# A change to a kernel

A Trainium2 kernel in raw Bass. Each change is traced through the code before it is run; then its result is given, and at the end why.

## The inputs

From the reference program:

~~~python
D_MODEL = 1024
BATCH = 1
SEQ = 512
DEPTH = 2
DEC_BATCH = 8
DEC_SEQ = 4
PAST_LEN = 512
PAGE_SIZE = 128
MIX_WIDTH = D_MODEL
W_A = MIX_WIDTH // 4
W_B = MIX_WIDTH // 4
W_C = MIX_WIDTH // 4
W_D = MIX_WIDTH - W_A - W_B - W_C
A_HEADS = 4
A_HEAD_DIM = W_A // A_HEADS
ROT_DIM = A_HEAD_DIM // 4
ROPE_THETA = 500000.0
IDX_HEADS = 4
IDX_DIM = 32
IDX_ROT_DIM = IDX_DIM // 4
TOPK_MAX = 256
Q_BLOCK = 128
B_HEAD = 64
B_HEADS = W_B // B_HEAD
DECAY_LORA = 32
AAA_LORA = 32
GATE_LORA = 64
B_PROJ = 3 * W_B + DECAY_LORA + AAA_LORA + GATE_LORA
LNX_EPS = 64e-5
C_CONV = 3
D_HEADS = 4
D_BLOCK = W_D // D_HEADS
D_CONV = 4
LRU_C = 8.0
N_EXPERTS = 16
N_GROUPS = 4
EXPERTS_PER_GROUP = N_EXPERTS // N_GROUPS
TOP_K_EXPERTS = 2
D_EXPERT = 256
LN_EPS = 1e-5
DEEPNORM_ALPHA = (2 * DEPTH) ** 0.25
DEEPNORM_BETA = (8 * DEPTH) ** -0.25
A_Q = 0
A_K = A_Q + W_A
A_V = A_K + W_A
A_QI = A_V + W_A
A_KI = A_QI + IDX_HEADS * IDX_DIM
A_WI = A_KI + IDX_DIM
A_END = A_WI + IDX_HEADS
~~~

The reference program's inputs, by name, type and shape:

~~~text
x_prompt: float32 [1, 512, 1024]
x_sample: float32 [8, 4, 1024]
cache_k: float32 [2, 40, 128, 4, 64]
cache_v: float32 [2, 40, 128, 4, 64]
cache_ik: float32 [2, 40, 128, 32]
page_table: int32 [8, 4]
state_rwkv: float32 [2, 8, 4, 64, 64]
state_rwkv_shift: float32 [2, 8, 1, 896]
state_conv_c: float32 [2, 8, 2, 256]
state_conv_d: float32 [2, 8, 3, 256]
state_lru: float32 [2, 8, 256]
w_in: float32 [2, 1024, 3108]
w_out: float32 [2, 1024, 1024]
idx_ln_g: float32 [2, 32]
idx_ln_b: float32 [2, 32]
rwkv_mu: float32 [2, 896]
rwkv_w0: float32 [2, 256]
rwkv_w2: float32 [2, 32, 256]
rwkv_a0: float32 [2, 256]
rwkv_a2: float32 [2, 32, 256]
rwkv_g2: float32 [2, 64, 256]
rwkv_kk: float32 [2, 256]
rwkv_ka: float32 [2, 256]
rwkv_rk: float32 [2, 4, 64]
rwkv_lnx_g: float32 [2, 256]
rwkv_lnx_b: float32 [2, 256]
convc_w: float32 [2, 3, 256]
convd_w: float32 [2, 4, 256]
convd_b: float32 [2, 256]
lru_gx_w: float32 [2, 4, 64, 64]
lru_gx_b: float32 [2, 256]
lru_ga_w: float32 [2, 4, 64, 64]
lru_ga_b: float32 [2, 256]
lru_lam: float32 [2, 256]
ln1_g: float32 [2, 1024]
ln1_b: float32 [2, 1024]
ln2_g: float32 [2, 1024]
ln2_b: float32 [2, 1024]
w_router: float32 [1024, 16]
router_bias: float32 [16]
moe_w_gate: float32 [2, 16, 1024, 256]
moe_w_up: float32 [2, 16, 1024, 256]
moe_w_down: float32 [2, 16, 256, 1024]
~~~

## The kernel

This version passes the check below. Parts that the changes do not touch are left out, as marked.

~~~python
from contextlib import ExitStack
import numpy as np
import concourse.bass as bass
from concourse import mybir
F32 = mybir.dt.float32
I32 = mybir.dt.int32
ALU = mybir.AluOpType
ACT = mybir.ActivationFunctionType
AX = mybir.AxisListType
DM = 1024
SEQ = 512
DEPTH = 2
DB, DS = 8, 4
# ... lines 14 to 16 left out
NS = DB * DS
T = SEQ + NS
# ... lines 19 to 21 left out
NT = SEQ // P
WA = 256
ACOLS = 932
C_QI, C_KI, C_WI = 768, 896, 928
HALF = T // 2
QUART = ACOLS // 4
# ... lines 28 to 30 left out
TOPK_P, TOPK_S = 128, 129
# ... lines 32 to 43 left out
def groups_of(shared, own):
    return tuple((slice(32 * j, 32 * j + 32), shared if j == 3 else own) for j in range(4))
# ... lines 46 to 57 left out
def counts(names):
    return {name: n + 1 for n, name in enumerate(names.split())}
# ... lines 60 to 67 left out
PARAM, PARAM_W = offsets([
# ... lines 69 to 71 left out
    ("lora", 256), ("gxw", 256), ("gaw", 256), ("idxg", 32), ("idxb", 32),
# ... lines 73 to 128 left out
RW_PE = counts("bar0 ab0 bar1 ab1 kar0 d2_0 d2t_0 d2_1 d2t_1 kar1 d4_0 d4t_0 d4_1 d4t_1 tb0 tb1 d8_0 d8_1 tv0 tv1 "
# ... lines 130 to 132 left out
RW_DVE = counts("q0 dt0 q1 dt1 km0 d2_0 d2_1 km1 d4_0 d4_1 x8_0 x8_1 x4_0 x4_1 x2_0 x2_1 x1_0 x1_1 s_q s_km z1_0 z1_1 s_x "
                "z2_0 z2_1 s_z z3_0 z3_1 s_pp pp0 pp1 gx0 gx1 t1 t2 s_rc t3 t4 t5 s_w t6 s_u0 t7 s_u1 t8 s_t0 s_t1")
RW_ACT = counts("d2t_0 d2t_1 d4t_0 d4t_1 tb0 tb1 tv0 tv1 ta0 ta1 tk0 tk1 wv0 wv1 xt_0 xt_1 ft_0 ft_1 s_t s_wv pp0 pp1 "
                "y0 s_y y1")
PER_LAYER = dict(
# ... lines 138 to 141 left out
    lam_abs=1, lam_exp=1, lam_sum=1, lam_log=1, job_mm=12, job_out=12, conv_done=2, kk_in=1, cum_ready=1, bonus_in=1,
    dz_ready=1, d_tanh=1, gate_sq=1, gelu_in=1, gelu_tanh=1, om_ready=1, om_sqrt=1, exps_ready=1,
    rw_in=1, rw_mm=len(RW_PE), rw_v=len(RW_DVE), rw_a=len(RW_ACT),
    yn_in=1, gate_out=1, yn_mm=3, yn_std=1, rw_done=1, state_out=64,
    kr_ready=1, tr_mm=6, tr_copied=6, tr_sample=2, idx_mm=3, relu_done=12, rl_used=12,
    lg_mm=4, lg_taken=4, lg_ready=4, p_exp=4, p_ready=4, pt_mm=16, pt_copied=16, pv_mm=4, ya_copied=4,
    s_prep=1, s_idx_mm=1, s_relu=1, s_sums=1, s_tr_mm=1, s_score=1, selected=1, qb_ready=1,
# ... lines 149 to 162 left out
def nth(l, name, n):
    return l * PER_LAYER[name] + (n + START.get(name, 0))
# ... lines 165 to 168 left out
def memory(arena):
# ... lines 170 to 189 left out
    m.param = lambda name: view(PV0 + PARAM[name][0], PARAM[name][1])
# ... lines 191 to 194 left out
    m.A = view(A0, 5, ACOLS)
# ... lines 196 to 213 left out
    m.Z = view(R1, 7, TP)
    m.yb = m.yT[:, 0:2, :]
    m.bonus, m.gb = m.yT[:, 2:4, :], m.yT[:, 6:8, :]
# ... lines 217 to 230 left out
    m.AR, m.KE, m.BE, m.V_ = view(R2 + 6 * TP, 2, 2, TP), m.kf, m.bv, m.Z[:, 4:6, :]
# ... lines 232 to 245 left out
    m.TB, m.T = view(XT0 + 1024, 2, DB, CH), view(XT0 + 2048, 8, 2, CH)
# ... lines 247 to 262 left out
    m.qT, m.kT, m.kiT, m.qiT = view(X0, 2, T), view(X0 + 2 * T, 2, T), view(X0 + 4 * T, T), view(X0 + 5 * T, T)
# ... lines 264 to 268 left out
    m.KR, m.ik = view(D0 + 2 * T + 256, 5, P), view(D0 + 4 * T, 2, PAST)
# ... lines 270 to 273 left out
    m.lg = [view(at, 4, P * (i + 1)) for i, at in enumerate((LN0 + DM, LN0, R1, R1 + 4096))]
# ... lines 275 to 285 left out
    m.before, m.all1 = view(YT0, P), view(YT0 + P, P)
# ... lines 287 to 295 left out
        arena = ctx.enter_context(nc.sbuf_tensor("arena", [P, ARENA], F32))
        pages = ctx.enter_context(nc.sbuf_tensor("pages", [1, DB * NPAGE], I32))
        ints = ctx.enter_context(nc.sbuf_tensor("ints", [P, 23], I32))
        ps = ctx.enter_context(nc.psum_tensor("ps", [P, 8, 512], F32))
# ... lines 300 to 324 left out
def sync_program(sp, s, m, din, dout):
# ... lines 326 to 335 left out
    for l in range(DEPTH):
# ... lines 337 to 410 left out
        for k, xg_in in enumerate((s["xg0_in"], s["xg1_in"])):
# ... lines 412 to 430 left out
        with sp.If(extra > 0):
            sp.wait_ge(s["down_mm"], nth(l, "down_mm", PASSES))
            with sp.Fori(0, SPARE // 2) as e:
                for k, xg_in in enumerate((s["xg0_in"], s["xg1_in"])):
# ... lines 435 to 450 left out
def pool_program(pool, s, m, din, dout):
# ... lines 452 to 464 left out
    def conv_c(l, j):
        convc = m.param("convc").rearrange("p (j b t) -> p j b t", j=2, b=DB)
        tail = m.small("convc").rearrange("p (j c) -> p j c", j=2)
        cw = m.param("cw")
# ... lines 469 to 495 left out
    for l in range(DEPTH):
        pool.wait_ge(s["rows_ready"], nth(l, "rows_ready", 1))
        for name, a, w in (("k", WA, WA), ("v", 2 * WA, WA), ("ik", C_KI, 32)):
            pool.dma_start(layer_of(dout[name + "_p"], l).rearrange("(i p) f -> p i f", p=P), m.A[:, 0:NT, a:a + w])\
                .then_inc(s["rows_stored"], 16)
            pool.dma_start(layer_of(dout[name + "_s"], l), m.A[0:NS, NT, a:a + w]).then_inc(s["rows_stored"], 16)
# ... lines 502 to 533 left out
        for i, yg_in in enumerate((s["yg0_in"], s["yg1_in"], s["yg2_in"], s["yg3_in"], s["yg4_in"])):
# ... lines 535 to 549 left out
def tensor_program(pe, s, m, ps):
    ident = m.const("ident")
    def row_tile(i):
        return slice(i * P, i * P + (P if i < NT else NS))
    def row_projection(l):
        for h, (a, w) in enumerate(((0, 512), (512, ACOLS - 512))):
# ... lines 556 to 579 left out
        for c in range(KC):
            mm = pe.matmul(ps[:, k % 2, 0:w], m.xT[:, c, row_tile(i)], m.wa[:, c, a:a + w],
                           start=c == 0, stop=c == KC - 1)
        mm.then_inc(s["rows_mm"], 1)
    def sample_rows(l):
        pe.wait_ge(s["rows_copied"], nth(l, "rows_copied", 2 * NT - 1))
        for c in range(KC):
            for j in range(4):
                mm = pe.matmul(ps[32 * j:32 * j + 32, 0, 0:QUART], m.xT[:, c, SEQ:T], m.wa[:, c, QUART * j:QUART * j + QUART],
                               start=c == 0, stop=c == KC - 1, skip_group_check=True)
        mm.then_inc(s["rows_mm"], 1)
    def columns(l, *chunks):
        for n in chunks:
            pe.wait_ge((s["wf0_in"], s["wf1_in"], s["wf2_in"])[n % 3], nth(l, f"wf{n % 3}_in", 16 * (n // 3 + 1)))
            if n >= 2:
                pe.wait_ge(s["fm_copied"], nth(l, "fm_copied", n - 1))
            for c in range(KC):
                for h in range(2):
                    mm = pe.matmul(ps[:, 2 + 2 * h + n % 2, 0:HALF], m.wf[n % 3][:, c, :],
                                   m.xT[:, c, h * HALF:h * HALF + HALF], start=c == 0, stop=c == KC - 1)
# ... lines 600 to 610 stand in the diff
            mm.then_inc(s["tr_mm"], 1)
    def indexer(l, i):
# ... lines 613 to 620 stand in the diff
        mm.then_inc(s["idx_mm"], 1)
    def sample_indexer(l):
        pe.wait_ge(s["s_prep"], nth(l, "s_prep", 1))
        pe.wait_ge(s["ik_in"], nth(l, "ik_in", 16 * DB * NPAGE))
        for h in range(4):
            pe.matmul(ps[:, 7, 256 + NS * h:256 + NS * h + NS], m.wb_in[0:NS, h, :], ident[0:NS, 0:NS], start=True, stop=True)
        for c in range(NPAGE):
            for g in range(2):
                for j in range(4):
                    q, a = slice(32 * j, 32 * j + 32), 16 * (2 * c + g)
                    pe.matmul(ps[:, (7, 0, 1, 6)[j], a:a + 16], m.ik[q, g, P * c:P * c + P], m.QI[q, g, :, :],
                              start=True, stop=True)
        for h in range(4):
            q = slice(32 * h, 32 * h + 32)
# ... lines 635 to 641 stand in the diff
        mm.then_inc(s["s_tr_mm"], 1)
    def product(l, job, lhsT, rhs):
        if job >= 2:
            pe.wait_ge(s["job_out"], nth(l, "job_out", job - 1))
# ... lines 646 to 660 stand in the diff
        pe.wait_ge(s["bonus_in"], nth(l, "bonus_in", 1))
        for p in range(2):
            product(l, 6 + p, m.const("ones_head"), m.bonus[:, p, :])
    def lru_gates(l):
        for a, w in enumerate(("gxw", "gaw")):
            for p in range(2):
                pe.wait_ge(s["conv_done"], nth(l, "conv_done", p + 1))
                product(l, 8 + 2 * a + p, m.param(w)[:, 128 * p:128 * p + 128], m.xc[:, p, :])
    def projections(l):
        if l:
            row_projection_behind_norm(l)
        else:
            row_projection(l)
        pe.wait_ge(s["const_in"], 64)
# ... lines 675 to 697 stand in the diff
        eye = m.const("eye")
        def v(name):
            pe.wait_ge(s["rw_v"], nth(l, "rw_v", RW_DVE[name]))
        def a(name):
            pe.wait_ge(s["rw_a"], nth(l, "rw_a", RW_ACT[name]))
        def diagonal(out, lhsT, rhs, start=True, stop=True, check=False):
            for h in range(2):
                q = slice(64 * h, 64 * h + 64)
                mm = pe.matmul(out[q], lhsT[q], rhs[q], start=start, stop=stop, skip_group_check=check)
            return mm
        def cut(t, g, k):
            n = CH * (4 * g + k // 2)
            return t[:, k % 2, n:n + CH]
        def both(g, k):
            n = CH * (4 * g + k // 2)
            return m.AR[:, :, k % 2, n:n + CH]
        def wide(bank, lhsT, rhs):
            for k in range(8):
                n = P * (k % 4)
                mm = diagonal(ps[:, bank + k // 4, n:n + P], lhsT(k), rhs(k))
# ... lines 718 to 727 left out
        pe.wait_ge(s["rw_in"], nth(l, "rw_in", 1))
        pe.wait_ge(s["fm_copied"], nth(l, "fm_copied", NCH))
        pe.wait_ge(s["job_out"], nth(l, "job_out", 12))
# ... lines 731 to 791 left out
        for n, t in enumerate((m.BE, m.KE, m.V_, AE)):
# ... lines 793 to 897 left out
    def y_gates(l, bank, part):
        for p in range(2):
            o = ps[:, bank[p], 0:SEQ] if part.stop == SEQ else ps[:, bank[p], 64 + NS * p:64 + NS * p + NS]
            mm = pe.matmul(o, m.param("lora")[64:128, 128 * p:128 * p + 128], m.Z[64:128, 6, part], start=True, stop=True)
        mm.then_inc(s["yn_mm"], 1)
    def prompt_attention(l):
        def logits(i):
            if i >= 2:
                pe.wait_ge(s["lg_taken"], nth(l, "lg_taken", i))
            for h in range(4):
                q = slice(64 * (h % 2), 64 * (h % 2) + 64)
                w = P * (i + 1)
                a = (2 * i + h % 2, w * (h // 2)) if i < 2 else (h, 0)
                mm = pe.matmul(ps[:, a[0], a[1]:a[1] + w], m.qT[q, h // 2, P * i:P * i + P], m.kT[q, h // 2, 0:P * (i + 1)],
                               start=True, stop=True)
            mm.then_inc(s["lg_mm"], 1)
        def values(i, h):
            pe.wait_ge(s["pt_copied"], nth(l, "pt_copied", 4 * i + h + 1))
            q = slice(64 * (h % 2), 64 * (h % 2) + 64)
            for c in range(i + 1):
                mm = pe.matmul(ps[q, 6 + i % 2, P * (h // 2):P * (h // 2) + P], m.A[:, c, 512 + 64 * h:576 + 64 * h],
# ... lines 919 to 937 left out
        y_gates(l, (7, 3), slice(0, SEQ))
# ... lines 939 to 943 left out
        y_gates(l, (6, 6), slice(SEQ, T))
# ... lines 945 to 952 left out
    def sample_logits(l):
        spread = m.const("spread")
        bias = m.bias[3]
        for g in range(2):
# ... lines 957 to 966 left out
            for p in range(2):
                pe.matmul(ps[:, a + 1, 0:NS], m.QB[:, p, 4 * g:4 * g + 4, :].rearrange("p b m -> p (b m)"), m.kT[:, p, SEQ:T],
# ... lines 969 to 971 left out
    def sample_attention(l):
        for g in range(2):
# ... lines 974 to 987 left out
            for j in range(4):
                mm = pe.matmul(ps[32 * j:32 * j + 32, 6 + g, 0:WA], m.s_pTn[g][0:NS, 32 * j:32 * j + 32],
                               m.A[0:NS, NT, 512:512 + WA], start=False, stop=True, skip_group_check=True)
# ... lines 991 to 996 left out
    def transposes_of_x(l, first, k, i):
        n = tokens(i)
        if k:
            pe.wait_ge(s["xt_copied"], nth(l, "xt_copied", first + k))
        pe.wait_ge(s["ln_mid"], nth(l, "ln_mid", first + k + 1))
# ... lines 1002 to 1145 left out
        rwkv(l)
        prompt_attention(l)
        sample_attention(l)
        output_projection(l)
        experts(l)
def scalar_program(act, s, m, ps, din, dout):
    def copy(out, in_):
        return act.activation(out, in_, ACT.Copy)
    def seqs(ap):
        return ap.rearrange("p (b t) -> p b t", t=DS)
    def projections(l):
        if l:
            rows_behind_norm(l)
        else:
            softplus_steps(l)
            for k in range(2 * NT):
                row_half(l, k, *divmod(k, NT))
        act.wait_ge(s["rows_mm"], nth(l, "rows_mm", 2 * NT + 1))
        for j in range(4):
            ins = copy(m.A[0:NS, NT, QUART * j:QUART * j + QUART], ps[32 * j:32 * j + 32, 0, 0:QUART])
# ... lines 1166 to 1207 stand in the diff
        for p in range(2):
            act.activation(m.za_tanh[:, p, :], m.za[:, p, :], ACT.Tanh, scale=m.lam[6][:, p:p + 1])
        for p in range(2):
            act.activation(m.a_lru[:, p, :], m.za[:, p, :], ACT.Exp, scale=m.minus_lam[:, p:p + 1])
        act.drain()
        act.activation(m.za, m.a_lru, ACT.Square).then_inc(s["d_tanh"], 1)
        columns(l, 13)
        act.wait_ge(s["gelu_in"], nth(l, "gelu_in", 1))
        act.activation(m.gelu, m.gelu, ACT.Tanh, scale=GELU_C).then_inc(s["gelu_tanh"], 1)
        columns(l, 14)
        act.wait_ge(s["om_ready"], nth(l, "om_ready", 1))
        act.activation(m.za, m.za, ACT.Sqrt).then_inc(s["om_sqrt"], 1)
        columns(l, 15, 16)
    def row_half(l, k, h, i):
        a, w = ((0, 512), (512, ACOLS - 512))[h]
        act.wait_ge(s["rows_mm"], nth(l, "rows_mm", k + 1))
        copy(m.A[:, i, a:a + w], ps[:, k % 2, 0:w]).then_inc(s["rows_copied"], 1)
    def rows_behind_norm(l):
        deviation(l - 1, 5, 0, 0)
# ... lines 1227 to 1239 left out
    def columns(l, *chunks):
        shift = m.small("shift").rearrange("p (n c) -> p n c", c=9)
        for n in chunks:
            act.wait_ge(s["fm_mm"], nth(l, "fm_mm", n + 1))
            first, second = ps[:, 2 + n % 2, 0:HALF], ps[:, 4 + n % 2, 0:HALF]
            if n in GATES:
                gb = m.gb[:, GATES[n], :]
                copy(gb[:, 0:HALF], first)
                copy(gb[:, HALF:T], second).then_inc(s["fm_copied"], 1)
                continue
            if n >= 15:
                act.wait_ge(s["fc_used"], nth(l, "fc_used", 1))
            elif n >= 4:
                act.wait_ge(s["fm_used"], nth(l, "fm_used", n - 3))
            sample = seqs(second[:, SEQ - HALF:HALF])
            if n < 7:
                z = MIXED[n]
                copy(shift[:, z, 0:1], second[:, SEQ - HALF - 1:SEQ - HALF])
                copy(shift[:, z, 1:9], sample[:, :, DS - 1])
                act.activation(m.Z[:, z, 0:HALF], first, ACT.Copy, scale=m.rest[:, z:z + 1])
                act.activation(m.Z[:, z, HALF:T], second, ACT.Copy, scale=m.rest[:, z:z + 1])
            copy(m.fm_p[n % 4][:, 3:3 + HALF], first)
            copy(m.fm_p[n % 4][:, 3 + HALF:3 + SEQ], second[:, 0:SEQ - HALF])
            copy(m.fm_s[n % 4][:, :, 3:7], sample).then_inc(s["fm_copied"], 1)
    def softplus_steps(l):
        act.wait_ge(s["lam_abs"], nth(l, "lam_abs", 1))
        act.activation(m.lam[1], m.lam[0], ACT.Exp, scale=-1.0).then_inc(s["lam_exp"], 1)
        act.wait_ge(s["lam_sum"], nth(l, "lam_sum", 1))
        act.activation(m.lam[3], m.lam[2], ACT.Ln).then_inc(s["lam_log"], 1)
    def job(l, j, out, func, width, bias=None):
        act.wait_ge(s["job_mm"], nth(l, "job_mm", j + 1))
        b = 6 - 6 * (j % 2)
        for o, i in ((out[:, 0:SEQ], ps[:, b, :]), (out[:, SEQ:width], ps[:, b + 1, 0:width - SEQ])):
            ins = copy(o, i) if func == ACT.Copy else act.activation(o, i, func) if bias is None else \
                act.activation(o, i, func, bias=bias)
        ins.then_inc(s["job_out"], 1)
# ... lines 1276 to 1315 left out
            return copy(m.yb[:, :, 256 * g:256 * g + 256].rearrange("p q (c t) -> p q c t", t=CH),
                        ps[:, 2 * g + 1, :].rearrange("p (c q t) -> p q c t", q=2, t=CH))
        mm("h_4")
        read(0).then_inc(s["rw_a"], 1)
        mm("s_y")
        copy(m.yb[:, :, SEQ:T], ps[:, 7, 0:P].rearrange("p (q t) -> p q t", q=2)[:, :, 0:NS]).then_inc(s["rw_a"], 1)
        mm("y_7")
        read(1).then_inc(s["rw_a"], 1)
    def y_norm(l):
        act.wait_ge(s["fc_used"], nth(l, "fc_used", 2))
        act.wait_ge(s["yn_mm"], nth(l, "yn_mm", 2))
        for p in range(2):
            ins = copy(m.gate[:, p, 0:SEQ], ps[:, (7, 3)[p], :])
        ins.then_inc(s["gate_out"], 1)
        act.wait_ge(s["yn_mm"], nth(l, "yn_mm", 3))
        copy(m.gate[:, :, SEQ:T], ps[:, 6, 64:64 + 2 * NS].rearrange("p (q t) -> p q t", q=2))
        for p in range(2):
            act.activation(m.y2[:, p, 0:SEQ], ps[:, 4 + p, :], ACT.Sqrt, bias=m.const("eps")[:, 1:2], scale=1.0 / 64)
        act.activation(m.y2[:, :, SEQ:T], ps[:, 6, 0:2 * NS].rearrange("p (q t) -> p q t", q=2), ACT.Sqrt,
                       bias=m.const("eps")[:, 1:2], scale=1.0 / 64).then_inc(s["yn_std"], 1)
# ... lines 1336 to 1348 stand in the diff
            act.wait_ge(s["s_sums"], nth(l, "s_sums", 1))
        act.wait_ge(s["idx_mm"], nth(l, "idx_mm", 4 - i))
        for h in range(4):
            k = 4 * (3 - i) + h
            if k >= 2:
                act.wait_ge(s["rl_used"], nth(l, "rl_used", k - 1))
            act.activation(m.relu[h % 2][:, 0:P * (i + 1)], ps[:, (6, 7, 0, 1)[h], 0:P * (i + 1)], ACT.Relu, scale=32 ** -0.5)\
                .then_inc(s["relu_done"], 1)
    def sample_indexer(l):
        act.wait_ge(s["s_idx_mm"], nth(l, "s_idx_mm", 1))
        copy(m.WB, ps[:, 7, 256:256 + 4 * NS].rearrange("p (h b t) -> p b h t", h=4, t=DS))
        dots = m.relu[0].rearrange("p (c j n) -> p c j n", j=4, n=16)
        for j, bank in enumerate((7, 0, 1, 6)):
            act.activation(dots[:, :, j, :], ps[:, bank, 0:P].rearrange("p (c n) -> p c n", n=16), ACT.Relu, scale=32 ** -0.5)
            ins = act.activation(m.relu_n[0:NS, j, :], ps[0:NS, bank, P:P + NS], ACT.Relu, scale=32 ** -0.5)
        ins.then_inc(s["s_relu"], 1)
    def sample_scores(l):
        act.wait_ge(s["s_tr_mm"], nth(l, "s_tr_mm", 1))
        copy(m.score[3][0:NS, 0:PAST], ps[0:NS, 0, :]).then_inc(s["s_score"], 1)
    def attention(l):
        def exps(i):
            act.wait_ge(s["lg_ready"], nth(l, "lg_ready", i + 1))
            for h in range(4):
                x = m.lg[i][:, h, :]
                ins = act.activation(x, x, ACT.Exp, bias=m.nmax[i][:, h:h + 1], accum_out=m.ssum[i][:, h:h + 1])
            ins.then_inc(s["p_exp"], 1)
# ... lines 1375 to 1410 left out
        for p in range(2):
            for h in range(2):
                q, head = slice(64 * h, 64 * h + 64), DS * (2 * p + h)
                turned_back = ps[q, 2:4, P * p:P * p + P].rearrange("p g (j n) -> p g j n", j=4)
                ins = copy(m.yT[q, p, SEQ:T].rearrange("p (g j t) -> p g j t", g=2, t=DS), turned_back[:, :, :, head:head + DS])
        ins.then_inc(s["attn_done"], 1)
    def deviation(l, first, k, i):
        n = tokens(i)
        act.wait_ge(s["ln_var"], nth(l, "ln_var", first + k + 1))
        act.activation(m.std[k % 2][0:n], m.mv[k % 2][0:n, 1:2], ACT.Sqrt, bias=m.const("eps")[0:n, 0:1])\
            .then_inc(s["ln_std"], 1)
    def columns_of_x(l, first, k, i):
        n = tokens(i)
        act.wait_ge(s["ln_in"], nth(l, "ln_in", 32 + 32 * (first > 0)))
        act.wait_ge(s["xt_mm"], nth(l, "xt_mm", first + k + 1))
        for c in range(KC // 2 if first + k == 4 else KC):
            ins = act.activation(m.xT[:, c, P * i:P * i + n], ps[:, 4 + c // 4, n * (c % 4):n * (c % 4) + n], ACT.Identity,
                                 bias=m.lnc[:, 1, c:c + 1], scale=m.lnc[:, 0, c:c + 1])
        ins.then_inc(s["xt_copied"], 1)
    def mixed_norm(l):
# ... lines 1431 to 1433 left out
        for j in range(4):
            ins = copy(m.mix_s[0:NS, WA * j:WA * j + WA], ps[32 * j:32 * j + 32, 6, 0:WA])
        ins.then_inc(s["mix_copied"], 1)
        for k, i in enumerate(MIXED_ORDER):
# ... lines 1438 to 1510 left out
def vector_program(dve, s, m, ps):
# ... lines 1512 to 1516 left out
    def softplus(l):
        L = m.lam
        stt(L[0], m.param("lam"), -1.0, m.param("lam"), mul, ALU.max).then_inc(s["lam_abs"], 1)
        ts(L[7], m.param("lam"), -1.0, 0.0, mul, ALU.max)
        ts(m.omka, m.param("ka"), -1.0, 1.0, mul, add)
        ts(m.rest, m.param("mu"), -1.0, 1.0, mul, add)
# ... lines 1523 to 1549 left out
    def row_stage(l):
        dve.wait_ge(s["rows_copied"], nth(l, "rows_copied", 2 * NT + 1))
        ki = m.A[:, :, C_KI:C_KI + 32]
# ... lines 1553 to 1563 left out
        qk = m.A[:, :, 0:512].rearrange("p i (h d) -> p i h d", d=64)
        rotate(qk[:, :, :, 0:8], qk[:, :, :, 8:16], table("cos_q", 8, 8), table("sin_q", 8, 8), m.rope_q)
        qi = m.A[:, :, C_QI:C_KI].rearrange("p i (h d) -> p i h d", d=32)
        rotate(qi[:, :, :, 0:4], qi[:, :, :, 4:8], table("cos_i", 4, 4), table("sin_i", 4, 4), m.rope_i)
        wi = m.A[:, :, C_WI:ACOLS]
# ... lines 1569 to 1574 left out
        tt(m.ki_c, m.ki_c, m.param("idxg").unsqueeze(1).broadcast_to([P, 5, 32]), mul)
        dve.drain()
        tt(ki, m.ki_c, m.param("idxb").unsqueeze(1).broadcast_to([P, 5, 32]), add)
# ... lines 1578 to 1583 left out
        dve.tensor_copy(m.KR[:, 0:NT].rearrange("p i (h d) -> p i h d", d=32),
                        m.A[:, 0:NT, C_KI:C_KI + 32].unsqueeze(2).broadcast_to([P, NT, 4, 32]))
        dve.tensor_copy(m.KR[0:NS, NT].rearrange("p (h d) -> p h d", d=32),
                        m.A[0:NS, NT, C_KI:C_KI + 32].unsqueeze(1).broadcast_to([NS, 4, 32]))
        dve.tensor_copy(m.wb_in[0:NS], m.A[0:NS, NT, C_WI:ACOLS].unsqueeze(2).broadcast_to([NS, 4, P]))
        dve.drain().then_inc(s["kr_ready"], 1)
    def taps(out, src, w, first, bias=None):
        n = len(w)
        width = SEQ if len(src.shape) == 2 else DS
        def at(k):
            return src[:, first + k:first + k + width] if len(src.shape) == 2 else src[:, :, first + k:first + k + width]
        ts(out, at(0), w[0], bias, mul, add) if bias is not None else ts(out, at(0), w[0], None, mul)
        for k in range(1, n):
            dve.drain()
            ins = stt(out, at(k), w[k], out, mul, add)
        return ins
    def mix(l, *chunks):
        mu = m.param("mu")
        shift = m.param("shift").rearrange("p (n b) -> p n b", b=DB)
        for n in chunks:
            z = MIXED[n]
            fp, fs, zs = m.fm_p[n % 4], m.fm_s[n % 4], seqs(m.Z[:, z, SEQ:T])
            dve.tensor_copy(fs[:, :, 2], shift[:, z, :])
            dve.drain()
            dve.wait_ge(s["fm_copied"], nth(l, "fm_copied", n + 1))
            stt(m.Z[:, z, 0:SEQ], fp[:, 2:2 + SEQ], mu[:, z:z + 1], m.Z[:, z, 0:SEQ], mul, add)
            stt(zs, fs[:, :, 2:6], mu[:, z:z + 1], zs, mul, add).then_inc(s["fm_used"], 1)
    def key_squares(l):
        k = m.Z[:, 2:4, :]
        dve.drain()
        for p in range(2):
            ts(m.nkk[:, p, :], k[:, p, :], m.param("kkw")[:, p:p + 1], None, mul)
        dve.drain()
        tt(m.bv, m.nkk, m.nkk, mul).then_inc(s["kk_in"], 1)
    def decays(l):
        dve.wait_ge(s["job_out"], nth(l, "job_out", 2))
        for p in range(2):
            dve.tensor_tensor_scan(m.en[:, p, :], m.const("reset"), m.ea[:, p, :], 0.0, mul, add)
        dve.drain()
        tt(m.ea, m.en, m.ea, sub).then_inc(s["cum_ready"], 1)
    def key_rates(l):
        dve.wait_ge(s["job_out"], nth(l, "job_out", 4))
        for p in range(2):
            ts(m.kf[:, p, :], m.aa[:, p, :], m.param("ka")[:, p:p + 1], m.omka[:, p:p + 1], mul, add)
        dve.drain()
        tt(m.kf, m.kf, m.Z[:, 2:4, :], mul)
    def bonus(l):
        dve.drain()
        for p in range(2):
            stt(m.bonus[:, p, :], m.Z[:, p, 0:T], m.param("rk")[:, p:p + 1], m.kf[:, p, 0:T], mul, mul)
        dve.drain().then_inc(s["bonus_in"], 1)
    def key_norms(l):
        dve.wait_ge(s["job_out"], nth(l, "job_out", 6))
# ... lines 1637 to 1643 left out
        dve.wait_ge(s["job_out"], nth(l, "job_out", 8))
        tt(m.bonus, m.bonus, m.Z[:, 4:6, 0:T], mul)
        dve.drain()
        dve.wait_ge(s["exps_ready"], nth(l, "exps_ready", 1))
    def conv_d(l, j):
        convd = m.param("convd").rearrange("p (j b t) -> p j b t", j=2, b=DB)
        tail = m.small("convd").rearrange("p (j c) -> p j c", j=2)
        dw, db = m.param("dw"), m.param("db")
        n = 7 + 2 * j
        xb = n % 4
        dve.tensor_copy(m.fm_s[xb][:, :, 0:3], convd[:, j, :, :])
        dve.drain()
        dve.wait_ge(s["fm_copied"], nth(l, "fm_copied", n + 1))
        w = [dw[:, 4 * j + k:4 * j + k + 1] for k in range(4)]
        taps(m.xc[:, j, 0:SEQ], m.fm_p[xb], w, 0, db[:, j:j + 1])
        taps(seqs(m.xc[:, j, SEQ:T]), m.fm_s[xb], w, 0, db[:, j:j + 1]).then_inc(s["conv_done"], 1)
        dve.tensor_copy(tail[:, j, 0:3], m.fm_p[xb][:, SEQ:3 + SEQ])
        dve.tensor_copy(tail[:, j, 3:27].rearrange("p (b t) -> p b t", t=3), m.fm_s[xb][:, :, 4:7]).then_inc(s["fm_used"], 2)
    def lru_decay(l):
        dve.wait_ge(s["gate_sq"], nth(l, "gate_sq", 1))
        stt(m.gelu, m.gelu, 1.0, m.gb, add, mul).then_inc(s["gelu_in"], 1)
        dve.wait_ge(s["job_out"], nth(l, "job_out", 12))
# ... lines 1666 to 1672 left out
    def lru(l):
# ... lines 1674 to 1676 left out
        us, as_ = m.gx[:, :, SEQ:T].rearrange("p q (b t) -> p q b t", t=DS), m.a_lru[:, :, SEQ:T].rearrange("p q (b t) -> p q b t", t=DS)
        h0 = m.param("lru").rearrange("p (q b) -> p q b", b=DB)
        tt(m.hs[:, :, 0:DB], as_[:, :, :, 0], h0, mul)
        dve.drain()
        tt(us[:, :, :, 0], us[:, :, :, 0], m.hs[:, :, 0:DB], add)
        dve.memset(as_[:, :, :, 0], 0.0)
        dve.drain()
        for p in range(2):
            dve.tensor_tensor_scan(m.hs[:, p, :], m.a_lru[:, p, :], m.gx[:, p, :], 0.0, mul, add)
        dve.drain()
        tail = m.small("lru").rearrange("p (q c) -> p q c", q=2)
        dve.tensor_copy(tail[:, :, 0:1], m.hs[:, :, SEQ - 1:SEQ])
        dve.tensor_copy(tail[:, :, 1:9], m.hs[:, :, SEQ:T].rearrange("p q (b t) -> p q b t", t=DS)[:, :, :, DS - 1])
        for p in range(2):
            stt(m.yT[:, 6 + p, :], m.gelu[:, p, :], 0.5, m.hs[:, p, :], mul, mul)
        dve.drain()
    def columns(l):
        dve.wait_ge(s["rows_mm"], nth(l, "rows_mm", 2 * NT + 1))
        dve.memset(m.Z[:, :, T:TP], 0.0)
        dve.wait_ge(s["fc_used"], nth(l, "fc_used", 0))
# ... lines 1697 to 1729 stand in the diff
        select_rounds(1)
        lru(l)
        dve.drain().then_inc(s["small_ready"], 1)
    def chunk_inputs(l):
        tt(m.AR[:, 0], m.nkk, m.ea, mul)
        tt(m.BE, m.bv, m.en, mul)
        tt(m.KE, m.kf, m.en, mul)
        dve.drain()
        tt(m.AR[:, 1], m.Z[:, 0:2, :], m.ec, mul)
        dve.tensor_copy(m.pc, m.ec[:, :, 0:SEQ].rearrange("p q (c t) -> p c q t", t=CH)[:, :, :, CH - 1])
        dve.tensor_copy(m.ec_s, m.ec[:, :, SEQ:T].rearrange("p q (b t) -> p q b t", t=DS)[:, :, :, DS - 1])
        dve.drain().then_inc(s["rw_in"], 1)
    def rwkv(l):
        eye = m.const("eye")
        def mm(name):
            dve.wait_ge(s["rw_mm"], nth(l, "rw_mm", RW_PE[name]))
        def a(name):
            dve.wait_ge(s["rw_a"], nth(l, "rw_a", RW_ACT[name]))
        def mask(out, in_, name):
            k, w = in_.shape[1], CONST[name][1]
# ... lines 1750 to 1754 left out
        def select(n):
            for _ in range(n):
                selection_quarter(*divmod(next(quarters), 4))
        def first(g):
            mm(f"bar{g}")
            for j in range(2):
                k = slice(4 * j, 4 * j + 4)
                mask(m.Q[g][:, k, 0:2], tile(2 * g + j, P, 4), "near_incl")
                ins = mask(m.E[g][:, k], tile(2 * g + j, P, 4)[:, :, 0:CH], "far")
            ins.then_inc(s["rw_v"], 1)
            mm(f"ab{g}")
            mask(m.DT[g], tile(4 + g), "near_t").then_inc(s["rw_v"], 1)
        def keys(g):
            mm(f"kar{g}")
            for j in range(2):
                ins = mask(m.KM[g][:, 4 * j:4 * j + 4], tile((6, 4)[g] + j, P, 4), "strict_incl")
            ins.then_inc(s["rw_v"], 1)
# ... lines 1772 to 1778 left out
        first(0)
        first(1)
# ... lines 1781 to 1820 left out
        for g in range(2):
            mm(f"gx{g}")
            for j in range(2):
                k = slice(4 * j, 4 * j + 4)
# ... lines 1825 to 1827 left out
                ins = tt(m.RCx[g][:, k].rearrange("p (c q) t -> p c q t", q=2), x[:, :, 0:CH].rearrange("p (c q) t -> p c q t", q=2),
                         RC[:, n:n + 2], add)
            ins.then_inc(s["rw_v"], 1)
# ... lines 1831 to 1880 left out
        dve.wait_ge(s["yn_mm"], nth(l, "yn_mm", 1))
        for p in range(2):
            stt(m.yc[:, p, 0:SEQ], ps[:, 4 + p, :], -1.0 / 64, m.yb[:, p, 0:SEQ], mul, add)
        stt(m.yc[:, :, SEQ:T], ps[:, 6, 0:2 * NS].rearrange("p (q t) -> p q t", q=2), -1.0 / 64, m.yb[:, :, SEQ:T], mul, add)
        dve.drain()
        tt(m.y2, m.yc, m.yc, mul).then_inc(s["yn_in"], 1)
    def y_rates(l, p):
        dve.wait_ge(s["yn_std"], nth(l, "yn_std", 1))
        dve.reciprocal(m.y2[:, p, :], m.y2[:, p, :])
    def y_scaled(l):
        dve.drain()
        tt(m.yc, m.yc, m.y2, mul)
        dve.drain()
        for p in range(2):
            ts(m.yc[:, p, :], m.yc[:, p, :], m.param("lnxg")[:, p:p + 1], m.param("lnxb")[:, p:p + 1], mul, add)
    def y_out(l):
        dve.drain()
        tt(m.yc, m.yc, m.bonus, add)
        dve.drain()
# ... lines 1900 to 1906 stand in the diff
                dve.tensor_copy(m.QI[32 * j:32 * j + 32, :, h, :], src[:, :, j, :])
        dve.drain().then_inc(s["s_prep"], 1)
    def sample_sums(l):
        dve.wait_ge(s["s_relu"], nth(l, "s_relu", 1))
        R = m.relu[0].rearrange("p (c n) -> p c n", c=4)
        tt(R, R, m.WB.rearrange("p b h t -> p (b h t)").unsqueeze(1).broadcast_to([P, 4, P]), mul)
        dve.drain()
        R = m.relu[0].rearrange("p (c h t) -> p c h t", h=4, t=DS)
        S4 = m.sums.rearrange("p c (b t) -> p (c b) t", t=DS)
        tt(S4, R[:, :, 0, :], R[:, :, 1, :], add)
        for h in (2, 3):
            dve.drain()
            ins = tt(S4, S4, R[:, :, h, :], add)
        ins.then_inc(s["s_sums"], 1)
        new = m.score[3][0:NS, PAST:T]
        ts(new, m.relu_n[0:NS, 0, :], m.A[0:NS, NT, C_WI:C_WI + 1], None, mul)
        for h in range(1, 4):
            dve.drain()
            stt(new, m.relu_n[0:NS, h, :], m.A[0:NS, NT, C_WI + h:C_WI + h + 1], new, mul, add)
        dve.drain()
        tt(new, new, m.const("new_bias")[0:NS], add)
        dve.drain()
    def scores(l, i):
        w, c = P * (i + 1), 3 - i
        for h in range(4):
            dve.drain()
            dve.wait_ge(s["relu_done"], nth(l, "relu_done", 4 * c + h + 1))
            wi = m.A[:, i, C_WI + h:C_WI + h + 1]
            if h:
                ins = stt(m.score[c], m.relu[h % 2][:, 0:w], wi, m.score[c], mul, add)
            else:
                ins = ts(m.score[c], m.relu[0][:, 0:w], wi, None, mul)
            ins.then_inc(s["rl_used"], 1)
        dve.drain()
        tt(m.score[c][:, w - P:w], m.score[c][:, w - P:w], m.const("causal"), add)
        dve.drain()
    CHAINS = [(slice(0, P), TOPK_P)] * 3 + [(slice(0, NS), TOPK_S)]
    TAKEN = -3e38
# ... lines 1945 to 1952 stand in the diff
        for c, rows in chains:
            left = CHAINS[c][1] - 8 * r
            if left < 8:
                dve.memset(m.top8[c][rows, left:8], 3e38)
                dve.drain()
            dve.match_replace(m.score[c][rows], m.top8[c][rows], m.score[c][rows], TAKEN)
        dve.drain()
    def selection_quarter(r, q):
        if q % 2 == 0:
            dve.drain()
        for c in ((0, 1), (2, 3))[q % 2]:
            rows = CHAINS[c][0]
            if q < 2:
                dve.max(m.top8[c][rows], m.score[c][rows])
            else:
                dve.match_replace(m.score[c][rows], m.top8[c][rows], m.score[c][rows], TAKEN)
    def finish_selection():
        selection_round(16)
        for c, (rows, topk) in enumerate(CHAINS):
            ts(m.bias[c][rows], m.score[c][rows], TAKEN, NEG, ALU.is_gt, mul)
        dve.drain()
        for c in range(3):
            w = m.chain_w[c]
            tt(m.bias[c][:, w - P:w], m.bias[c][:, w - P:w], m.const("causal"), add)
        tt(m.bias[3][0:NS, PAST:T], m.bias[3][0:NS, PAST:T], m.const("new_bias")[0:NS], add)
# ... lines 1978 to 1983 stand in the diff
            for h in range(2):
                q = slice(64 * h, 64 * h + 64)
                dve.tensor_copy(m.QB[q, p, :, DS * (2 * p + h):DS * (2 * p + h) + DS], seqs(m.qT[q, p, SEQ:T]))
        dve.drain().then_inc(s["qb_ready"], 1)
    def attention(l):
        def masked(i):
            w = P * (i + 1)
            x = m.lg[i]
            bias = m.bias[3 - i] if i else m.const("causal")
            dve.wait_ge(s["lg_mm"], nth(l, "lg_mm", i + 1))
            if i < 2:
                ins = tt(x.rearrange("p (a b) n -> p a b n", b=2),
                         ps[:, 2 * i:2 * i + 2, 0:2 * w].rearrange("p b (a n) -> p a b n", n=w),
                         bias.unsqueeze(1).unsqueeze(1).broadcast_to([P, 2, 2, w]), add)
            else:
                ins = tt(x, ps[:, 0:4, 0:w], bias.unsqueeze(1).broadcast_to([P, 4, w]), add)
            ins.then_inc(s["lg_taken"], 1)
            dve.drain()
            dve.tensor_reduce(m.nmax[i], x, AX.X, ALU.max, negate=True).then_inc(s["lg_ready"], 1)
# ... lines 2003 to 2034 left out
    def rate(l, first, k, i):
        n = tokens(i)
        dve.wait_ge(s["ln_std"], nth(l, "ln_std", first + k + 1))
        dve.reciprocal(m.std[k % 2][0:n], m.std[k % 2][0:n])
        dve.drain()
    def scale(l, first, k, i):
        n = tokens(i)
        rate(l, first, k, i)
        ts(m.x[0:n, i, :], m.x[0:n, i, :], m.mv[k % 2][0:n, 0:1], m.std[k % 2][0:n], sub, mul).then_inc(s["ln_mid"], 1)
        dve.drain()
    def gain(l, first, k, i):
        n = tokens(i)
        dve.wait_ge(s["ln_in"], nth(l, "ln_in", 32 + 32 * (first > 0)))
        dve.wait_ge(s["xt_mm"], nth(l, "xt_mm", first + k + 1))
# ... lines 2049 to 2051 left out
    def mixed_norm(l):
# ... lines 2053 to 2063 left out
        for k, i in enumerate(MIXED_ORDER):
            residual(k, i)
            stats(k, i)
            scale(l, 0, k, i)
# ... lines 2068 to 2077 left out
        for c in range(KC // 2, KC):
            ins = ts(m.xT[:, c, P * i:P * i + P], ps[:, 5, P * (c % 4):P * (c % 4) + P], m.lnc[:, 0, c:c + 1],
                     m.lnc[:, 1, c:c + 1], mul, add)
        ins.then_inc(s["xt_late"], 1)
# ... lines 2082 to 2087 left out
    def experts_norm(l):
        combine(l, 0, 0)
        for i in range(5):
# ... lines 2091 to 2094 left out
            scale(l, 5, i, i)
# ... lines 2096 to 2262 left out
    dve.memset(m.A[:, NT, :], 0.0)
# ... lines 2264 to 2270 left out
    for l in range(DEPTH):
# ... lines 2272 to 2278 left out
        columns(l)
# ... lines 2280 to 2284 left out
def kernel(x_prompt, x_sample, cache_k, cache_v, cache_ik, page_table, state_rwkv, state_rwkv_shift,
# ... lines 2286 to 2309 left out
    def put(name, a, rows=slice(0, P)):
        at, w = PARAM[name]
        params[:, rows, at:at + w] = a.reshape(L, -1, w)
# ... lines 2313 to 2325 left out
    put("lora", np.concatenate([arr(rwkv_w2), arr(rwkv_a2), arr(rwkv_g2)], 1))
    for name, w in (("gxw", lru_gx_w), ("gaw", lru_ga_w)):
        g = np.zeros((L, P, 2, P), np.float32)
        for h in range(4):
            q = slice(64 * (h % 2), 64 * (h % 2) + 64)
# ... lines 2331 to 2385 left out
~~~

## The check

Each version is built for the chip and then run in the instruction-level simulator with its race detector on. The run must end, and the outputs must be finite and agree with the reference within bounds. A version can fail by a data race, a semaphore race, a deadlock, NaN or inf, wrong values, a read of memory that it has not written, or a refusal by the build. The simulator fills memory that was never written with NaN and refuses most reads of bytes that still belong to an earlier tile.

## Change 1, to the kernel above

~~~diff
--- before.py
+++ after.py
@@ -600,11 +600,10 @@
             mm.then_inc(s["fm_mm"], 1)
     def head_transposes(l, first):
         pe.wait_ge(s["kr_ready"], nth(l, "kr_ready", 1))
-        srcs = [m.A[:, :, 128 * k:128 * k + 128] for k in range(4)] + [m.A[:, :, C_QI:C_QI + 128], m.KR]
+        srcs = [m.A[:, :, C_QI:C_QI + 128], m.KR] + [m.A[:, :, 128 * k:128 * k + 128] for k in range(4)]
+        if first:
+            pe.wait_ge(s["job_out"], nth(l, "job_out", 4))
         for b in range(first, first + 3):
-            if b >= 3:
-                pe.wait_ge(s["tr_copied"], nth(l, "tr_copied", b - 2))
-                pe.wait_ge(s["tr_sample"], nth(l, "tr_sample", 1))
             for i in range(NT):
                 pe.transpose(ps[:, (6, 7, 0)[b % 3], 128 * i:128 * i + 128], srcs[b][:, i, :], ident)
             mm = pe.transpose(ps[:, 1, NS * b:NS * b + NS], srcs[b][0:NS, NT, :], ident[0:NS, 0:NS])
@@ -613,8 +612,10 @@
         if i < 3:
             pe.wait_ge(s["relu_done"], nth(l, "relu_done", 4 * (3 - i)))
         else:
-            pe.wait_ge(s["job_out"], nth(l, "job_out", 4))
+            pe.wait_ge(s["s_relu"], nth(l, "s_relu", 1))
         for h in range(4):
+            if i == 2 and h == 2:
+                pe.wait_ge(s["s_score"], nth(l, "s_score", 1))
             q = slice(32 * h, 32 * h + 32)
             mm = pe.matmul(ps[:, (6, 7, 0, 1)[h], 0:P * (i + 1)], m.qiT[q, P * i:P * i + P], m.kiT[q, 0:P * (i + 1)],
                            start=True, stop=True)
@@ -635,7 +636,7 @@
             mm = pe.matmul(ps[0:NS, (7, 0, 1, 6)[h], P:P + NS], m.qiT[q, SEQ:T], m.kiT[q, SEQ:T], start=True, stop=True)
         mm.then_inc(s["s_idx_mm"], 1)
     def sample_scores(l):
-        pe.wait_ge(s["relu_done"], nth(l, "relu_done", 12))
+        pe.wait_ge(s["relu_done"], nth(l, "relu_done", 4))
         pe.wait_ge(s["s_sums"], nth(l, "s_sums", 1))
         for c in range(NPAGE):
             mm = pe.transpose(ps[0:NS, 0, P * c:P * c + P], m.sums[:, c, :], ident)
@@ -646,15 +647,16 @@
         width, b = rhs.shape[1], 6 - 6 * (job % 2)
         pe.matmul(ps[:, b, :], lhsT, rhs[:, 0:SEQ], start=True, stop=True)
         pe.matmul(ps[:, b + 1, 0:width - SEQ], lhsT, rhs[:, SEQ:width], start=True, stop=True).then_inc(s["job_mm"], 1)
-    def loras(l):
+    def lora(l, a):
         pe.wait_ge(s["lora_act"], nth(l, "lora_act", 1))
-        pe.wait_ge(s["s_relu"], nth(l, "s_relu", 1))
-        for a, rows in enumerate((slice(0, 32), slice(32, 64))):
-            for p in range(2):
-                product(l, 2 * a + p, m.param("lora")[rows, 128 * p:128 * p + 128], m.Z[rows, 6, :])
+        pe.wait_ge(s["relu_done"], nth(l, "relu_done", 12))
+        rows = slice(32 * a, 32 * a + 32)
+        for p in range(2):
+            product(l, 2 * a + p, m.param("lora")[rows, 128 * p:128 * p + 128], m.Z[rows, 6, :])
     def key_norms(l):
         pe.wait_ge(s["kk_in"], nth(l, "kk_in", 1))
-        pe.wait_ge(s["s_score"], nth(l, "s_score", 1))
+        pe.wait_ge(s["tr_copied"], nth(l, "tr_copied", 6))
+        pe.wait_ge(s["tr_sample"], nth(l, "tr_sample", 2))
         for p in range(2):
             product(l, 4 + p, m.const("ones_head"), m.bv[:, p, :])
     def bonuses(l):
@@ -675,23 +677,26 @@
         pe.wait_ge(s["params_in"], nth(l, "params_in", 16))
         columns(l, 0, 1)
         head_transposes(l, 0)
-        head_transposes(l, 3)
         columns(l, 2)
         sample_indexer(l)
-        loras(l)
+        columns(l, 3)
         indexer(l, 3)
-        columns(l, 3)
+        columns(l, 4)
+        sample_scores(l)
         indexer(l, 2)
-        columns(l, 4)
+        columns(l, 5)
         indexer(l, 1)
-        columns(l, 5)
-        sample_scores(l)
-        columns(l, 6, 7)
+        columns(l, 6)
+        lora(l, 0)
+        columns(l, 7)
+        lora(l, 1)
         columns(l, 8)
+        head_transposes(l, 3)
+        columns(l, 9)
         key_norms(l)
-        columns(l, 9)
+        columns(l, 10)
         bonuses(l)
-        columns(l, 10, 11)
+        columns(l, 11)
         lru_gates(l)
         columns(l, 12, 13, 14, 15, 16)
     def rwkv(l):
@@ -1166,42 +1171,46 @@
         ins.then_inc(s["rows_copied"], 1)
         act.wait_ge(s["ki_var"], nth(l, "ki_var", 1))
         act.activation(m.kist[1], m.kist[1], ACT.Sqrt, bias=m.const("eps")[:, 0:1], scale=1.0 / 32).then_inc(s["ki_std"], 1)
-        columns(l, 0, 1)
+        columns(l, 0)
         act.wait_ge(s["fm_used"], nth(l, "fm_used", 1))
         act.activation(m.Z[0:32, 6, :], m.Z[0:32, 6, :], ACT.Tanh)
         act.activation(m.Z[64:128, 6, :], m.Z[64:128, 6, :], ACT.Sigmoid).then_inc(s["lora_act"], 1)
+        columns(l, 1)
         head_columns(l, 0)
-        head_columns(l, 3)
         columns(l, 2)
         sample_indexer(l)
+        columns(l, 3)
+        relus(l, 3)
+        columns(l, 4)
+        sample_scores(l)
+        relus(l, 2)
+        columns(l, 5)
+        relus(l, 1)
+        columns(l, 6)
         for p in range(2):
             job(l, p, m.ea[:, p, :], ACT.Sigmoid, TP, m.param("w0")[:, p:p + 1])
+        columns(l, 7)
         for p in range(2):
             job(l, 2 + p, m.aa[:, p, :], ACT.Sigmoid, TP, m.param("a0")[:, p:p + 1])
-        relus(l, 3)
         act.wait_ge(s["cum_ready"], nth(l, "cum_ready", 1))
         act.activation(m.ea, m.ea, ACT.Exp, scale=-DECAY)
         act.activation(m.ec, m.en, ACT.Exp, scale=-DECAY)
         act.activation(m.en, m.en, ACT.Exp, scale=DECAY).then_inc(s["exps_ready"], 1)
-        columns(l, 3)
-        relus(l, 2)
-        columns(l, 4)
-        relus(l, 1)
-        columns(l, 5)
-        sample_scores(l)
-        columns(l, 6, 7)
         columns(l, 8)
+        head_columns(l, 3)
+        columns(l, 9)
         for p in range(2):
             job(l, 4 + p, m.bv[:, p, :], ACT.Sqrt, TP)
-        columns(l, 9)
+        columns(l, 10)
         for p in range(2):
             job(l, 6 + p, m.bonus[:, p, :], ACT.Copy, T)
-        columns(l, 10, 11)
+        columns(l, 11)
         for p in range(2):
             job(l, 8 + p, m.gx[:, p, :], ACT.Sigmoid, T, m.param("gxb")[:, p:p + 1])
         for p in range(2):
             job(l, 10 + p, m.za[:, p, :], ACT.Sigmoid, T, m.param("gab")[:, p:p + 1])
         act.drain()
+        act.wait_ge(s["rw_in"], nth(l, "rw_in", 1))
         act.activation(m.gelu, m.gb, ACT.Square, scale=0.044715 ** 0.5).then_inc(s["gate_sq"], 1)
         columns(l, 12)
         act.wait_ge(s["dz_ready"], nth(l, "dz_ready", 1))
@@ -1336,13 +1345,13 @@
     def head_columns(l, first):
         if first == 0 and l:
             act.wait_ge(s["x_kept"], nth(l, "x_kept", 0))
-        dst = [m.qT[:, 0, :], m.qT[:, 1, :], m.kT[:, 0, :], m.kT[:, 1, :], m.qiT, m.kiT]
+        dst = [m.qiT, m.kiT, m.qT[:, 0, :], m.qT[:, 1, :], m.kT[:, 0, :], m.kT[:, 1, :]]
         for b in range(first, first + 3):
             act.wait_ge(s["tr_mm"], nth(l, "tr_mm", b + 1))
-            act.activation(dst[b][:, 0:SEQ], ps[:, (6, 7, 0)[b % 3], :], ACT.Copy, scale=0.125 if b < 2 else 1.0)\
+            act.activation(dst[b][:, 0:SEQ], ps[:, (6, 7, 0)[b % 3], :], ACT.Copy, scale=0.125 if b in (2, 3) else 1.0)\
                 .then_inc(s["tr_copied"], 1)
         for b in range(first, first + 3):
-            ins = act.activation(dst[b][:, SEQ:T], ps[:, 1, NS * b:NS * b + NS], ACT.Copy, scale=0.125 if b < 2 else 1.0)
+            ins = act.activation(dst[b][:, SEQ:T], ps[:, 1, NS * b:NS * b + NS], ACT.Copy, scale=0.125 if b in (2, 3) else 1.0)
         ins.then_inc(s["tr_sample"], 1)
     def relus(l, i):
         if i == 3:
@@ -1697,33 +1706,38 @@
         for f in m.fm_p:
             dve.memset(f[:, 0:3], 0.0)
         rounds = iter(range(17))
-        def select_rounds(n):
+        def select_rounds(n, *chains):
             for _ in range(n):
-                selection_round(next(rounds))
+                selection_round(next(rounds) if not chains else 0, chains or (0, 1, 2, 3))
         mix(l, 0, 1)
         split_queries(l)
         mix(l, 2)
         key_squares(l)
         sample_sums(l)
-        decays(l)
+        mix(l, 3)
         scores(l, 3)
-        key_rates(l)
-        mix(l, 3)
+        select_rounds(1, 0)
+        mix(l, 4)
         scores(l, 2)
-        mix(l, 4)
+        start_selection(l)
+        select_rounds(1, 0, 3)
+        mix(l, 5)
         scores(l, 1)
-        bonus(l)
-        mix(l, 5)
-        block_queries(l)
-        start_selection(l)
         select_rounds(1)
         mix(l, 6)
-        select_rounds(3)
+        decays(l)
+        select_rounds(1)
+        key_rates(l)
+        bonus(l)
         conv_d(l, 0)
+        block_queries(l)
+        select_rounds(1)
+        conv_d(l, 1)
         key_norms(l)
         chunk_inputs(l)
-        conv_d(l, 1)
-        select_rounds(4)
+        select_rounds(3)
+        select_rounds(1, 1, 2, 3)
+        select_rounds(1, 1, 2)
         lru_decay(l)
         select_rounds(1)
         lru_input(l)
@@ -1900,7 +1914,7 @@
         tt(m.yT[:, 2:4, :], m.yc, m.gate, mul).then_inc(s["rw_done"], 1)
     def split_queries(l):
         dve.drain()
-        dve.wait_ge(s["tr_sample"], nth(l, "tr_sample", 2))
+        dve.wait_ge(s["tr_sample"], nth(l, "tr_sample", 1))
         for j in range(4):
             for h in range(4):
                 src = m.qiT[32 * h:32 * h + 32, SEQ:T].rearrange("p (g j t) -> p g j t", g=2, t=DS)
@@ -1945,8 +1959,8 @@
     def start_selection(l):
         dve.drain()
         dve.wait_ge(s["s_score"], nth(l, "s_score", 1))
-    def selection_round(r):
-        chains = [(c, rows) for c, (rows, topk) in enumerate(CHAINS) if 8 * r < topk]
+    def selection_round(r, some=(0, 1, 2, 3)):
+        chains = [(c, rows) for c, (rows, topk) in enumerate(CHAINS) if 8 * r < topk and c in some]
         for c, rows in chains:
             dve.max(m.top8[c][rows], m.score[c][rows])
         dve.drain()
@@ -1978,6 +1992,7 @@
         dve.drain()
     def block_queries(l):
         dve.drain()
+        dve.wait_ge(s["tr_sample"], nth(l, "tr_sample", 2))
         dve.memset(m.QB, 0.0)
         dve.drain()
         for p in range(2):
~~~

### Trace

1. Hunks in the diff's order.
 - `head_transposes`: source order becomes qi, KR, q0, q1, k0, k1; the second group waits `job_out` 4; `tr_copied`/`tr_sample` waits go. Banks 6, 7, 0 and 1.
 - `indexer`: i=3 waits `s_relu`; i=2 waits `s_score` before h=2. Banks 6, 7, 0, 1.
 - `sample_scores` (PE): `relu_done` 12 becomes 4. Bank 0.
 - `loras` splits into `lora(l, a)`, waiting `relu_done` 12; PE `key_norms` waits `tr_copied` 6 and `tr_sample` 2 instead of `s_score`.
 - PE `projections` and ACT `projections`: reordered; ACT gains a `rw_in` wait before the gelu square.
 - `head_columns`: destinations and the 0.125 scale follow the new order.
 - DVE `columns`: reordered; `select_rounds(n, *chains)`.
 - `split_queries` waits `tr_sample` 1; `selection_round` takes `some`; `block_queries` waits `tr_sample` 2.

2. Do sources and destinations still pair? Sources: b=0 qi, 1 KR, 2 q0, 3 q1, 4 k0, 5 k1. Destinations: qiT, kiT, qT0, qT1, kT0, kT1. Scale 0.125 falls on b=2,3, the two halves of q. Both sample and prompt copies use the same test, so the values are right.

3. First group in PSUM. b=0,1,2 write banks 6, 7, 0 and bank 1 at 0:32, 32:64, 64:96. ACT reads 6 after `tr_mm` 1, 7 after 2, 0 after 3, and bank 1 only after the third wait. PE therefore is not writing bank 1 when ACT reads it. Rows of banks 0 and 1 were evacuated before `kr_ready`, since `row_stage` waits `rows_copied` 2*NT+1.

4. `sample_indexer` writes 7, 0, 1, 6. It waits `s_prep`, which follows `split_queries`, which waits `tr_sample` 1, the last ACT copy of the first group. qiT and kiT are both complete then. Would qT1 or kT, not yet written, be read? It reads only `m.qiT`, `m.kiT`, `m.ik`, `m.QI` and `m.wb_in`. Closed.

5. Indexer and sample scores by counts. `indexer(3)` waits `s_relu` 1, so the four sample banks are read. `relus(3)` raises `relu_done` to 4. PE `sample_scores` waits 4 and `s_sums`, then writes bank 0, whose reader (h=2) was the third of those. `indexer(2)` waits 4*(3-2)=4, writes 6 and 7, then for h=2 waits `s_score` 1, after ACT has copied bank 0. `indexer(1)` waits 8. `lora(0)` waits 12, so banks 6, 7, 0, 1 are free for jobs 0 and 1. Jobs 2 and 3 wait `job_out` 1 and 2. No unordered bank.

6. Second group: `job_out` 4 frees all four banks (jobs 0/2 use 6,7; 1/3 use 0,1). b=3,4,5 repeat the pattern in bank 1 at 96:192. PE `key_norms` waits `tr_copied` 6 and `tr_sample` 2 before jobs 4 and 5 overwrite banks 6, 7, 0, 1. The removed `s_score` wait is carried by `indexer(2)` on PE and the chain behind it.

7. Deadlock, followed across engines. ACT `columns(0)` waits `fm_mm` 1; DVE `mix` 0 waits `fm_copied` 1 and gives `fm_used` 1; ACT then makes `lora_act` and does chunk 1. The old wait for `fm_used` 1 already named chunk 0 as the one in Z row 6. Chunk 4 needs `fm_used` 1, chunk 5 needs 2, chunk 6 needs 3, chunk 7 needs 4.
 ACT: columns 3, relus(3), columns 4, sample_scores, relus(2), columns 5, relus(1), columns 6, jobs 0-1. DVE: mix 3, scores(3), mix 4, scores(2), `s_score`, mix 5, scores(1), mix 6, `decays` (`job_out` 2). Each `mix n` precedes the scores for which ACT did chunk n first. `relus(2)` at k=4 needs `rl_used` 3, given by `scores(3)`; k=7 needs 6, given inside `scores(2)`. No cycle.

8. Later part. ACT does jobs 2-3 before waiting `cum_ready`; DVE `decays` needs only `job_out` 2. `key_rates` needs 4. `conv_d(0)` needs `fm_copied` 8, made by chunk 7 before `cum_ready`. `block_queries` needs `tr_sample` 2, from `head_columns(3)` after ACT chunk 8. `conv_d(1)` needs `fm_copied` 10; ACT chunk 9 needs `fm_used` 6, met by mix 5. DVE `key_norms` needs `job_out` 6, then 8: jobs 4-5 follow chunk 9, jobs 6-7 follow chunk 10, and `bonus_in` has already been raised. Chunk 11 needs `fm_used` 8, met by `conv_d(0)` (7+2=9). Chunk 13 needs 10, met by `conv_d(1)` (11).
 The new ACT wait on `rw_in` needs `chunk_inputs`, which depends on `job_out` 8 and `exps_ready`, both earlier on ACT. No cycle.

9. Number of selection rounds. Before: 1+3+4+1+1 = 10 for every chain. After, full rounds: 1+1+1+3+1+1 = 8. Chain 0 adds the two early ones; chain 3 adds one early and one in `(1, 2, 3)`; chains 1 and 2 add `(1, 2, 3)` and `(1, 2)`. All reach 10. Does passing r=0 spoil a partial round? `left = CHAINS[c][1] - 8 * r` stays at least 128, and full rounds use r=0..7, so no memset of `top8` applies. The quarters and `selection_round(16)` are unchanged and see ten rounds done.

10. Is each chain ready when first used? Chain 0 follows `scores(3)`, which ends in a drain; chain 3 follows `start_selection`, which waits `s_score`, with the new-token columns drained in `sample_sums`; the first full round follows `scores(1)`, which fills chain 2. `chains or (0, 1, 2, 3)` receives the tuple `(0,)`, which is truthy. Where `m.top8` lies is left out, so its earlier first write cannot be checked for overlap.

11. DVE neighbours. The Trainium skill warns that a same-engine read after write is not made safe by queue order. `bonus` begins with a drain after `key_rates`; `block_queries` drains first and last; `chunk_inputs` ends in a drain before `select_rounds(3)`. `decays` after mix 6 reads `ea`, not mix 6's output. `key_rates` reads Z 2:4, whose mix writes lie before many drains. ACT reads `ea` and `en` after `cum_ready`. These close.

12. `conv_d(1)` now precedes `chunk_inputs`. What order went with that? Formerly `conv_done` 2 implied that `chunk_inputs` had ended, so jobs 9-11 and all later ACT writes to `gx`, `za` and `gelu` followed it. Now only the gelu square is put behind `rw_in`; later `za_tanh` and `a_lru` come after it on ACT as well. Jobs 9-11 write gx row 1 and za unprotected, and `conv_d(1)` itself writes xc row 1 earlier. Their views are left out. Rows 0 of xc and gx were already unprotected in the passing order (job 8 needs only `conv_done` 1), which speaks against those two buffers sharing bytes with the rwkv operands; for za nothing printed settles it.

13. Lifetimes of moved writes. kT and qT1 are written later than before, into the same X0 views, ahead of their readers: `block_queries` waits `tr_sample` 2, and the prompt and sample logits come after PE's own wait in `key_norms`. m.A columns 0:512 are read later, but m.A stays whole for `values`. `ea` and `aa` are written later, after `relu_done` 12, so they meet fewer live indexer buffers than before.

14. Weighing: the bank hand-offs, counts and cross-engine waits all close, and the selection totals match. The riskiest new access is the set of ACT writes no longer ordered behind `chunk_inputs`; for gelu it is closed by `act.wait_ge(s["rw_in"], nth(l, "rw_in", 1))`, while za and top8 rest on layout lines left out. The forecast is a pass, with a data race over an unseen overlap as the remaining possibility.

Verdict before the run: it passes the check (chance of passing: 77 in 100).

### Result

The version passed the check. It also gave the right result on a Trainium2 chip.

## Why change 1 passed

A near version failed with a data race:

~~~text
RaceCondition: Single-core race (core 0)
READ(arena) without proper synchronization with prior op WRITE(arena) which is Activation instruction #118, but this READ is only synchronized with Activation instructions through #109.
Prior Instruction I-10114 : ACT Activation out=[dt.float32@arena_set+3283:[[52200, 128], [1, 32]]] in=[dt.float32@ps_set+608:[[4096, 128], [1, 32]], 0, 0.125, 0] func=ActivationFunctionType.Copy 
Current Instruction I-11536 : DVE TensorCopy out=[dt.float32@arena_set+4667:[[52200, 64], [32, 8], [1, 4]]] in=[dt.float32@arena_set+3283:[[52200, 64], [1, 32]]] 
~~~

From that version to this one:

~~~diff
--- before.py
+++ after.py
@@ -1211,4 +1211,5 @@
             job(l, 10 + p, m.za[:, p, :], ACT.Sigmoid, T, m.param("gab")[:, p:p + 1])
         act.drain()
+        act.wait_ge(s["rw_in"], nth(l, "rw_in", 1))
         act.activation(m.gelu, m.gb, ACT.Square, scale=0.044715 ** 0.5).then_inc(s["gate_sq"], 1)
         columns(l, 12)
@@ -1992,4 +1993,5 @@
     def block_queries(l):
         dve.drain()
+        dve.wait_ge(s["tr_sample"], nth(l, "tr_sample", 2))
         dve.memset(m.QB, 0.0)
         dve.drain()
~~~

The place that could most easily break is the sample half of q. The new order puts q's two halves in different transpose groups: `m.qT[:, 0, :]` is b=2, `m.qT[:, 1, :]` is b=3. `block_queries` reads both. `split_queries` now waits only for `tr_sample` 1, so the line that keeps the second half right is `dve.wait_ge(s["tr_sample"], nth(l, "tr_sample", 2))` in `block_queries`. In the kernel before the change, `split_queries` waited for 2 and covered it.

The near version lacks that line. Its message names ACT #118, a Copy with scale 0.125 from `ps` offset 608 = 512 + 32*3, which is bank 1, b=3: the sample columns of `m.qT[:, 1, :]`. The reader is a DVE copy of 32 columns on 64 partitions whose output is 8 runs of 4, the `m.QB` copy. DVE had synchronized with ACT only through #109. That fits the code: the latest ACT work that DVE waits for ahead of it is `job_out` 4, in `key_rates` (`fm_copied` 8, for `conv_d(0)`, is earlier on ACT), while ACT runs `head_columns(l, 3)` later, after chunk 8.

The deciding rule, that a cross-engine read needs a wait covering the write, is in the message and the Trainium skill's picture of independent engines. The near version also lacks the `rw_in` wait; its message says nothing of that, and no run of a version lacking only that wait is shown.

The trace in hindsight. Step 13 decided it: it closes `m.qT[:, 1, :]` with "`block_queries` waits `tr_sample` 2", the line whose absence fails the near version. Step 14 names the ACT writes after the moved `conv_d(1)` as riskiest, and the message names the query read instead.

Step 4 is false in "It reads only `m.qiT`, `m.kiT`, `m.ik`, `m.QI` and `m.wb_in`": the first matmul also takes `ident[0:NS, 0:NS]`, which is harmless.

The recount agrees on ten selection rounds per chain and on the `fm_used` totals 9 and 11. Steps 10 and 12 rested on left-out layout (`m.top8`, `m.za`, `m.gx`, `m.xc`); step 9 leans on an unprinted quarters iterator. The pass shows no overlap there that the race detector reports.

To carry over. When a reorder splits one buffer's writers into two groups and lowers an early wait to the first group, list every later reader on that engine that relied on the old wait and check that each waits for the second group.
